# A change to a kernel

A Trainium2 kernel in raw Bass. Each change is traced through the code before it is run; then its result is given, and at the end why.

## The inputs

From the reference program:

~~~python
D_MODEL = 1024
BATCH = 1
SEQ = 256
DEPTH = 2
GRID_W = 64
CTX_LEN = 256
HEAD_DIM = 64
ATTN_WIDTH = D_MODEL // 2
N_Q_HEADS = ATTN_WIDTH // HEAD_DIM
N_KV_HEADS = N_Q_HEADS // 4
GQA_GROUP = N_Q_HEADS // N_KV_HEADS
KV_WIDTH = N_KV_HEADS * HEAD_DIM
POOL_WINDOWS = (2, 4, 8, 16)
N_POOL_GROUPS = len(POOL_WINDOWS)
POOL_WIDTH = D_MODEL // 4
POOL_GROUP = POOL_WIDTH // N_POOL_GROUPS
N_FOURIER_GROUPS = 4
FOURIER_WIDTH = D_MODEL // 4
FOURIER_GROUP = FOURIER_WIDTH // N_FOURIER_GROUPS
MIX_WIDTH = ATTN_WIDTH + POOL_WIDTH + FOURIER_WIDTH
Q_END = ATTN_WIDTH
K_END = Q_END + KV_WIDTH
KV_END = K_END + KV_WIDTH
POOL_END = KV_END + POOL_WIDTH
IN_WIDTH = POOL_END + FOURIER_WIDTH
D_FF = -(-8 * D_MODEL // (3 * 256)) * 256
Q_BLOCK = 128
ROPE_THETA = 10000.0
EPS = 1e-6
DEPTH_2 = 1
D_MIX = D_MODEL
D_ATT = D_MIX // 2
ATT_HEAD_DIM = 64
ATT_HEADS = D_ATT // ATT_HEAD_DIM
D_MLSTM = D_MIX - D_ATT
MLSTM_HEADS = 4
MLSTM_HEAD_DIM = D_MLSTM // MLSTM_HEADS
def setup_inputs(seed=0):
    out = dict(first_inputs(seed))
    for name, value in second_inputs(seed + 1).items():
        if name != "x":
            out[name + "_2"] = value
    return out
def setup_inputs(seed=0):
    import zlib
    import numpy as np
    out = dict(_drawn_inputs(seed))
    spreads = {}
    factors = {'b_ada': 2.732,
     'g_mix': 4.772,
     'g_ffn': 2.847,
     'q_gain': 8.0,
     'k_gain': 8.0,
     'pool_scale': 6.508,
     'b_ada_2': 3.596,
     'norm1_g_2': 8.0,
     'conv_b_2': 64.0,
     'attn_out_g_2': 8.0,
     'mlstm_out_g_2': 8.0,
     'norm2_g_2': 8.0,
     'b_rg_2': 8.0,
     'b_re_2': 34.337,
     'norm_f_g_2': 8.755}
    for name, (base, spread) in spreads.items():
        noise = np.random.default_rng([zlib.crc32(name.encode()), seed]).standard_normal(out[name].shape)
        drawn = base * np.exp(spread * noise) if base else spread * noise
        out[name] = jnp.asarray(drawn.astype(out[name].dtype))
    for name, factor in factors.items():
        out[name] = (out[name] * factor).astype(out[name].dtype)
    return out
~~~

## The kernel

This version passes the check below. Parts that the changes do not touch are left out, as marked.

~~~python
import numpy as np
import concourse.bass as bass
from concourse import mybir
F32 = mybir.dt.float32
F32R = mybir.dt.float32r
BF16 = mybir.dt.bfloat16
I32 = mybir.dt.int32
U32 = mybir.dt.uint32
ALU = mybir.AluOpType
ACT = mybir.ActivationFunctionType
AX = mybir.AxisListType
D = 1024
KT = 8
NEG = -1.0e30
EPS = 1e-6
HALF = 11
# ... lines 17 to 23 left out
V_N1, V_N2, V_NF, V_CW, V_CB, V_AG, V_MG = 56, 64, 72, 80, 112, 120, 124
# ... lines 25 to 27 left out
S_ID, S_BD, S_COS, S_SIN = 0, 128, 256, 512
S_END = 768
B_R2, B_TRI, B_TRIT, B_SLT, B_IOTA, B_FREQ, B_MOD, B_PICK, B_PMOD = 0, 128, 384, 512, 640, 896, 897, 1025, 1281
B_END = 1282
# ... lines 32 to 95 left out
KB = 1024
BASE = 16512
SLOTS = 8
# ... lines 99 to 101 left out
        self.slot, self.landed, self.fill, self.used, self.after = slot, landed, fill, None, None
class Ring:
    def __init__(self, n):
        self.n, self.i, self.held, self.counts, self.inside, self.loads = n, 0, set(), [0] * n, [None] * n, []
    def plan(self, fill, hold=False, parts=1):
        while self.i % self.n in self.held:
            self.i += 1
        k = self.i % self.n
        self.i += 1
        if hold:
            self.held.add(k)
        self.counts[k] += 16 * parts
        load = Load(k, self.counts[k], fill)
        load.after, self.inside[k] = self.inside[k], load
        self.loads.append(load)
        return load
class Tile:
    def __init__(self, parts, n, N, pair=None):
        self.parts, self.n, self.N, self.out, self.pair, self.bank, self.after = parts, n, N, None, pair, None, None
def fm(ap, k):
    return ap.rearrange("p (k n) -> p k n", k=k)
def block_program(nc, A):
    def sem(name):
        return nc.alloc_semaphore(name)
    def at(name, shape, dt, off):
        return nc.alloc_sbuf_tensor_at(name, shape, dt, offset=BASE + off)
    oX, oH, oG, oR, oZ, oS, oW = 0, 16 * KB, 48 * KB, 92 * KB, 156 * KB, 176 * KB, 176 * KB + 9888
    o2 = oG + 16 * KB
    XT = at("XT", [128, KT, 512], F32, oX)
# ... lines 131 to 135 left out
    WH = [at(f"WH{i}", [128, HALF, 128], F32R, oW + i * 11264) for i in range(2)]
    WL = [at(f"WL{i}", [128, HALF, 128], F32R, oW + i * 11264 + 5632) for i in range(2)]
    QT = at("QT", [128, 4, 512], F32, oZ)
    KTr = at("KTr", [128, 512], F32, oZ + 8 * KB)
    Z = at("Z", [128, 4, 640], F32, oZ + 10 * KB)
    TMP = [at(f"TMP{i}", [128, 512], F32, oZ + 2 * KB * i) for i in range(8)]
    RES = at("RES", [128, S_END], F32, oS)
    ONES = at("ONES", [128, 128], F32, oS + 3072)
    VEC = at("VEC", [128, 304], F32, oS + 3584)
# ... lines 145 to 147 left out
    ST = at("ST", [128, 48], F32, oS + 8640)
    EB = at("EB", [128, 8], F32, oS + 8832)
# ... lines 150 to 162 left out
    PT = [at(f"PT{i}", [128, 4, 256], F32, oH + 24 * KB + 4 * KB * i) for i in range(2)]
    M2H = at("M2H", [128, 8, 256], F32R, oG)
    M2L = at("M2L", [128, 8, 256], F32R, oG + 8 * KB)
    QKM = at("QKM", [128, 8, 259], F32, o2)
    QK2 = at("QK2", [128, 8, 256], F32, o2 + 8320)
    TWO = at("TWO", [128, B_END], F32, o2 + 16512)
    GI = at("GI", [4, 256], F32, o2 + 23712)
# ... lines 170 to 176 stand in the diff
    KA = at("KA", [128, 4, 256], F32, oZ + 4 * KB)
    VA = at("VA", [128, 2, 512], F32, oZ + 8 * KB)
    VM = at("VM", [128, 2, 512], F32, oZ + 12 * KB)
    OM = at("OM", [128, 4, 256], F32, oZ + 16 * KB)
    ZU = [XT[:, 0, 256:512], at("ZU1", [128, 256], F32, oG + 2 * KB)[:, :]]
    RT2 = [at(f"RTA{j}", [128, 256], F32, oG + KB * j) for j in range(2)]
# ... lines 183 to 191 stand in the diff
    RB = at("RB", [128, 36], F32, oZ + 16 * KB + 1152)
    RT = at("RT", [128, 1700], F32, oZ)
    INTS = at("INTS", [128, 32], I32, oZ + 6912)
# ... lines 195 to 208 left out
    HT = [at(f"HT{i}", [128, 4, 32], F32, oH + 26 * KB + 512 * i) for i in range(2)]
# ... lines 210 to 215 left out
    PS = [nc.alloc_psum_tensor(f"ps{i}", [128, 512], F32) for i in range(8)]
    ident = RES[:, S_ID:S_BD]
# ... lines 218 to 221 left out
    d_ring = [sem(f"d_ring{k}") for k in range(SLOTS)]
    d_res, d_vec, d_wp, d_two, d_wr, d_out = (sem(n) for n in ("d_res", "d_vec", "d_wp", "d_two", "d_wr", "d_out"))
    s_init, s_vt, s_xt, s_x0, s_sc = (sem(n) for n in ("s_init", "s_vt", "s_xt", "s_x0", "s_sc"))
    s_amm, s_at, s_atr, s_mod = (sem(n) for n in ("s_amm", "s_at", "s_atr", "s_mod"))
    s_sqa, s_sqd, s_sum, s_ln, s_rstd, s_sg, s_t, s_affa, s_affp, s_hh, s_hl = (
# ... lines 227 to 242 stand in the diff
    ring = Ring(SLOTS)
    def token_load(name):
        return ring.plan(lambda e, k: e.dma_start(R[k][:, :].rearrange("p (a d) -> p a d", a=2),
# ... lines 246 to 255 left out
    def out_load(src, c0):
        lo, hi = pair_rows(src)
        rest = src[512:1024].rearrange("(k p) n -> p k n", p=128)
        def fill(e, k):
            dst = fm(R[k][:, :], 8)
            e.dma_start(dst[0:64, 0:4, :], lo[:, :, c0:c0 + 256]).then_inc(d_ring[k], 16)
            e.dma_start(dst[64:128, 0:4, :], hi[:, :, c0:c0 + 256]).then_inc(d_ring[k], 16)
            e.dma_start(dst[:, 4:8, :], rest[:, :, c0:c0 + 256]).then_inc(d_ring[k], 16)
        return ring.plan(fill, parts=3)
    def const_load(name, n):
        return ring.plan(lambda e, k: e.dma_start(R[k][:, 0:n], A[name]).then_inc(d_ring[k], 16), hold=True)
    tiles, ada = [], []
# ... lines 268 to 276 left out
    def plan_tiles(src, cols, N, fill=0, each=8):
# ... lines 278 to 287 left out
        def fill(e, k):
            dst = R[k][:, :].rearrange("p (k h n) -> p k h n", k=8, h=2)
            for g in range(2):
                e.dma_start(dst[:, :, g, :], v[:, :, g, 128 * j:128 * j + 128]).then_inc(d_ring[k], 16)
        load = ring.plan(fill, parts=2)
        for x in range(2):
            tiles.append(Tile([(load, 128 * x, 8)], 128, N, pair=x))
        load.used = (s_wl, len(tiles))
    tok = [token_load("x"), token_load("ctx")]
    for load in tok:
        load.used = (s_xt, 8)
    plan_ada(8)
    consts, first_of = [], {}
    for i in range(2):
        N = 512 if i == 0 else 256
# ... lines 303 to 316 left out
        for load in consts[i]:
# ... lines 318 to 324 left out
        ring.held = set()
        for half in range(2):
# ... lines 327 to 338 left out
            for c in range(4):
                pair = [(down_load(A["w_down"][i], HALF * half + k0, kn, 256 * c), kn) for k0, kn in ((0, 6), (6, 5))]
                for j in range(2):
                    tiles.append(Tile([(load, 128 * j, kn) for load, kn in pair], 128, N))
                    for load, _ in pair:
                        load.used = (s_wl, len(tiles))
# ... lines 345 to 351 stand in the diff
        if name == "g":
            load = column_load(A["w_in_2"][0], 3584, 8)
# ... lines 354 to 358 left out
            tiles.append(Tile([(load, 128 * (m % 2), 8)], 128, 256))
        load.used = (s_wl, len(tiles))
# ... lines 361 to 366 stand in the diff
            tiles[first_of["in", i] + j].out = (s_evi, 10 * i + j + 1)
    XR = {("out", 0): 0, ("down", 0, 0): 16, ("down", 0, 1): 32, ("out", 1): 48, ("down", 1, 0): 56, ("down", 1, 1): 64,
          "out2": 72}
    for key, n0 in XR.items():
# ... lines 371 to 392 left out
    for t, tile in enumerate(tiles):
        j = t - first_of["in2"]
        tile.bank = t % 4 if j < 0 else j if j < 4 else (j - 4) % 3 if j < N_IN2 else (j - N_IN2) % 4
        tile.after = last_in.get(tile.bank)
        last_in[tile.bank] = t
        if t < first_of["out2"]:
            last_in2 = dict(last_in)
# ... lines 400 to 403 left out
    one, two = "(a p) -> a p", "l (a p) -> (l a) p"
# ... lines 405 to 418 left out
        for dst, src in vector_rows[odd::2]:
# ... lines 420 to 464 left out
        load, k = ada[a], a % 8
# ... lines 466 to 480 left out
        elif b in (5, 8):
# ... lines 482 to 497 left out
        bias = VEC[:, col:col + 16].rearrange("p (g j) -> p g j", g=4).unsqueeze(3).to_broadcast([128, 4, 4, 3])
# ... lines 499 to 536 left out
    def act_norm(e, n, N, pooled, cols, shift, dst=None):
# ... lines 538 to 554 left out
    def dve_norm(e, n, N, scale, split=True, t0=None):
# ... lines 556 to 589 left out
    IN_ROOMS = more_rooms("WI", oG + 22 * KB, oG + 30 * KB)
    GU_ROOMS = more_rooms("WG", oG + 14 * KB, oG + 36 * KB)
# ... lines 592 to 606 stand in the diff
            n_dve += 1
# ... lines 608 to 621 left out
    def dve_high(e, t):
        if room[t][2]:
            e.wait_ge(s_mm, room[t][2])
        load, col, K = tiles[t].parts[0]
        e.wait_ge(d_ring[load.slot], load.landed)
# ... lines 627 to 632 stand in the diff
        for load, col, K in tiles[t].parts:
            e.wait_ge(d_ring[load.slot], load.landed)
            w, H = views(t, k0, load, col, K, room[t][0])
# ... lines 636 to 638 left out
    def dve_split(e, t):
        e.wait_ge(*high[t])
        k0 = 0
        for load, col, K in tiles[t].parts:
            w, H = views(t, k0, load, col, K, room[t][0])
            L = views(t, k0, load, col, K, room[t][1])[1]
            last = e.tensor_tensor(L, w, H.bitcast(F32), ALU.subtract)
            k0 += K
        last.then_inc(s_wl, 1)
# ... lines 648 to 654 left out
    bank_free = {}
    def pe_tile(e, t, xh, xl, ready, mid=None):
        tile, b = tiles[t], bank_of(t)
        n, N = tile.n, tile.N
# ... lines 659 to 674 left out
            last = e.matmul(b[0:n, 0:N], L[:, k, 0:n], xh(k, N), start=False, stop=(k == K - 1))
# ... lines 676 to 682 stand in the diff
            for j in range(4):
# ... lines 684 to 694 left out
    def pe_linear(e, t0, n, xh, xl, ready, after=None, mid=None):
        for j in range(n):
            if t0 not in fours:
                pe_tile(e, t0 + j, xh, xl, ready if j == 0 else None)
            elif j == 0:
                pe_four(e, t0, xh, xl, ready)
            elif j >= 4:
                pe_tile(e, t0 + j, xh, xl, None, None if mid is None else lambda: mid(j))
            if after is not None:
                after(j)
    def linear(split, e, t0, n, after=None, begun=0, then=None):
        for t in range(t0 + begun, t0 + 1):
            split(e, t)
# ... lines 708 to 718 stand in the diff
        linear(act_split, e, t0, n, after, begun, then)
    def dve_linear(e, t0, n, after=None, begun=0, then=None):
        linear(dve_split, e, t0, n, after, begun, then)
# ... lines 722 to 725 left out
    def dve_residual(e, t, key, i, j, gate, streams):
        e.wait_ge(s_mm, t + 1)
        for s in range(streams):
            sl = slice(256 * s, 256 * s + 256)
# ... lines 730 to 742 left out
        N = tiles[t].N
# ... lines 744 to 746 left out
        elif j in ROW_OF:
# ... lines 748 to 774 left out
        src, n = head_job(i, q)
# ... lines 776 to 789 left out
        e.activation(root, sums, ACT.Ln, bias=EB[0:128 if queries else 32, 0:1], scale=1.0 / 64).then_inc(s_kq, 1)
        e.wait_ge(s_kq, c + 1)
        e.activation(root, root, ACT.Exp, scale=-0.5).then_inc(s_kq, 1)
# ... lines 793 to 816 left out
        src, n = head_job(i, q)
        e.wait_ge(s_hbc, 3 * i + (q + 1) // 2 + 1)
        gain = VEC[:, V_QG + i:V_QG + i + 1] if q else VEC[:, V_KG + i:V_KG + i + 1]
# ... lines 820 to 888 left out
    def dve_in_end(e, i, j):
# ... lines 890 to 908 left out
        for a in fills_of(i, j):
# ... lines 910 to 934 stand in the diff
    def bank_out(i, b):
# ... lines 936 to 988 left out
        bank = PS[4 + m % 2]
# ... lines 990 to 1113 left out
    def pe_values2(e, m):
# ... lines 1115 to 1118 left out
        for lo, hi, n in ((0, 128, 1), (128, 256, 2)):
            for j in range(n):
                for g in range(2):
                    c = 128 * m + 64 * g
                    mm = e.matmul(PS[7][64 * g:64 * g + 64, lo:hi], VA[:, j, c:c + 64], PT2[g][:, j, lo:hi], start=(j == 0),
                                  stop=(j == n - 1))
                    if hi == 256 and j == 1:
                        mm.then_inc(s_pv, 1)
# ... lines 1127 to 1137 stand in the diff
            e.matmul(PS[4 + m // 2][:, c], bd, SQ[m // 2][:, c], start=True, stop=True).then_inc(s_hnm, 1)
    def act_roots_a(e):
        for x in range(2):
            e.wait_ge(s_hnm, 4 + 2 * x + 2)
            e.activation(SQ[x][:, :], PS[4 + x][:, :], ACT.Ln, bias=EB[:, 0:1], scale=1.0 / 64).then_inc(s_hln, 1)
        for x in range(2):
            e.wait_ge(s_hln, x + 1)
            e.activation(SQ[x][:, :], SQ[x][:, :], ACT.Exp, scale=-0.5).then_inc(s_hex, 1)
# ... lines 1146 to 1150 left out
    def dve_out_copy(e, o, bank, scale=None):
# ... lines 1152 to 1161 left out
    def dve_out(e, o, bank, m, lo, scale=None):
# ... lines 1163 to 1242 left out
        N, g = tiles[t].N, 11 * (2 * i + half) + m
# ... lines 1244 to 1256 left out
        N, g = tiles[t].N, 11 * (2 * i + half) + m
# ... lines 1258 to 1266 left out
        def ready(k):
            return (s_hl, 8 * n + k + 1)
        return ready
    def mixed(i):
        def ready(k):
            return (s_gl, (5 + k if k < 4 else 2 + 2 * k) if i == 0 else 17 + k)
        return ready
    def gated(i, half):
        def ready(k):
            return (s_fl, 11 * (2 * i + half) + k + 1)
        return ready
    def waiting(e, ready):
        return lambda k: e.wait_ge(*ready(k))
    GAP = {1: tuple(range(42, 48)), 2: tuple(range(48, 54)), 3: tuple(range(66, 72))}
    def pe_layer(e, i):
        N = 512 if i == 0 else 256
# ... lines 1283 to 1305 left out
        N, ns = (512, 2) if i == 0 else (256, 1)
        t0 = first_of["in", i]
# ... lines 1308 to 1340 left out
        N, ns = (512, 2) if i == 0 else (256, 1)
        t0 = first_of["in", i]
# ... lines 1343 to 1403 left out
        for q, (c, src) in enumerate(((c1, ang), (c2, rr), (c3, rr))):
# ... lines 1405 to 1422 left out
    def act_copy2(e, j):
# ... lines 1424 to 1427 left out
        src = bank_of(t)[:, 0:256]
        if name == "qa":
            e.activation(QA[:, m, :], src, ACT.Copy, scale=0.125).then_inc(s_evi, 1)
        elif name == "ka":
            e.activation(KA[:, m, :], src, ACT.Copy).then_inc(s_evi, 1)
        elif name in ("va", "v"):
            q = ROWS2[j]
            if q >= 2:
# ... lines 1436 to 1442 stand in the diff
            e.activation(QK2[:, c, :], src, ACT.Identity, bias=VEC[:, V_CB + c:V_CB + c + 1],
                         scale=VEC[:, V_CW + 24 + c:V_CW + 24 + c + 1]).then_inc(s_cv, 1)
# ... lines 1445 to 1454 left out
    def act_silu2(e, h):
        e.wait_ge(s_cvt, 6 * h + 6)
        for c in (h, 4 + h):
            e.activation(QK2[:, c, :], QK2[:, c, :], ACT.Silu).then_inc(s_cvs, 1)
    def pe_rows2(e, j):
        q = ROWS2[j]
        e.wait_ge(*tiles[first_of["in2"] + j].out)
# ... lines 1462 to 1467 stand in the diff
    def dve_rows2(e, j):
        q = ROWS2[j]
        e.wait_ge(s_ztr, 10 + q + 1)
        e.tensor_copy((VA if q < 4 else VM)[:, :, 128 * (q % 4):128 * (q % 4) + 128],
                      PS[3][:, 0:256].rearrange("p (a n) -> p a n", n=128)).then_inc(s_z, 1)
# ... lines 1473 to 1477 left out
    def pe_rotary2(e, m):
# ... lines 1479 to 1484 left out
        for x, src in enumerate((QA, KA)):
            last = e.matmul(PS[3][:, 256 * x:256 * x + 256], TWO[:, B_R2:B_R2 + 128], src[:, m, :], start=True, stop=True)
        last.then_inc(s_rp, 1)
    def dve_rotary2(e, m):
        e.wait_ge(s_rp, 6 + m + 1)
        e.wait_ge(s_cs, 2)
        for x, src in enumerate((QA, KA)):
# ... lines 1492 to 1498 stand in the diff
            pe_turn2(e, j - 11)
        if j in (13, 15, 17, 19):
            pe_values2(e, (j - 13) // 2)
        if 5 <= j < 9:
# ... lines 1503 to 1512 stand in the diff
            act_exp2(e, j - 9)
# ... lines 1514 to 1517 left out
        if j == 13:
# ... lines 1519 to 1533 stand in the diff
            for h in range(4):
# ... lines 1535 to 1540 stand in the diff
            dve_taps(e, j)
# ... lines 1542 to 1550 left out
            dve_gate_scan(e)
# ... lines 1552 to 1564 stand in the diff
    def dve_mixed2(e, m, src):
        e.wait_ge(s_m2h, m + 1)
# ... lines 1567 to 1582 stand in the diff
        e.wait_ge(s_mla, 1)
        e.activation(ab, ab, ACT.Exp, scale=-1.0).then_inc(s_mla, 1)
        e.wait_ge(s_mla, 2)
        e.activation(ab, ab, ACT.Ln, bias=ONES[0:4, 0:1]).then_inc(s_mla, 1)
    def act_gate_exps(e):
# ... lines 1588 to 1605 stand in the diff
        e.scalar_tensor_tensor(lf, GF[:, :], 0.0, ab, ALU.min, ALU.subtract).then_inc(s_mld, 1)
        e.wait_ge(s_mld, 1)
        for c in range(2):
            sl = slice(128 * c, 128 * c + 128)
            e.tensor_tensor_scan(cum[:, sl], ones4, lf[:, sl], 0.0, ALU.mult, ALU.add).then_inc(s_mld, 1)
# ... lines 1611 to 1617 left out
    def dve_gate_rest(e):
        e.wait_ge(s_mld, 6)
        e.tensor_tensor_scan(mm_[:, 128:256], bb[:, 128:256], bb[:, 128:256], S1[:, 0:1], ALU.max, ALU.max).then_inc(s_mld, 1)
        e.wait_ge(s_mld, 7)
        e.tensor_scalar(nm, mm_, -1.0, None, ALU.mult).then_inc(s_mld, 1)
# ... lines 1623 to 1734 stand in the diff
        dve_norm(e, 4, 256, one_scale(4, 8, V_N1), t0=first_of["in2"])
# ... lines 1736 to 1747 stand in the diff
            dve_square(e, 5, k, 256)
# ... lines 1749 to 1755 stand in the diff
        n = int(np.prod(shape))
# ... lines 1757 to 1781 left out
    LOADS = 6
    def expert_view(b, j):
        src = w_src[(0, 1, 0, 1, 2, 2)[j]]
# ... lines 1785 to 1789 left out
        src, kn = expert_view(b, j)
        load = ring.plan(lambda e, k: e.dma_start(fm(R[k][:, :], kn), src).then_inc(d_ring[k], 16))
        load.used = (X0.used, LOADS * b + j + 1)
# ... lines 1793 to 1807 left out
        for c0, n, wn, bn in ((0, 4, "w_rg_2", "b_rg_2"), (4, 32, "w_re_2", "b_re_2")):
# ... lines 1809 to 2024 left out
        slot, count, value = X.rooms[LOADS * b + j]
# ... lines 2026 to 2193 left out
    with nc.Block() as block:
# ... lines 2195 to 2239 left out
        def _(e):
            pool_mixer_weights(e, 0)
            pool_norm(e, 0, lambda k: MOD[:, 0, k, 1:2])
            pool_mixer_weights(e, 1)
# ... lines 2244 to 2249 stand in the diff
        def _(e):
            for load in tok:
# ... lines 2252 to 2260 stand in the diff
                e.dma_start(A["out"][0][128 * a:128 * a + 128, :], OUT[:, a, :]).then_inc(d_out, 16)
            e.wait_ge(d_out, 32)
# ... lines 2263 to 2291 left out
~~~

## The check

Each version is built for the chip and then run in the instruction-level simulator with its race detector on. The run must end, and the outputs must be finite and agree with the reference within bounds. A version can fail by a data race, a semaphore race, a deadlock, NaN or inf, wrong values, a read of memory that it has not written, or a refusal by the build. The simulator fills memory that was never written with NaN and refuses most reads of bytes that still belong to an earlier tile. The race detector takes semaphore waits and drains, with what follows from them, as order. Queue order serves between TensorE's matmuls and transposes, except in the row-tile case below; on another engine it does not order a compute instruction's write after an earlier compute instruction's read, whatever the distance. It also counts as data races, when nothing orders them, two engines on one PSUM bank and 32-partition quadrant, reads included; two matmuls from different row tiles of one tiling mode into one bank and quadrant; and two Pool instructions in which different Q7 cores both read or both write the same 16 partitions, the cores being counted from each operand's start partition. A wait on an engine's compute instruction covers its earlier compute instructions. Most reads of SBUF or PSUM bytes last written under another tensor's name are refused, padding included.

## Change 1, to the kernel above

~~~diff
--- before.py
+++ after.py
@@ -170,7 +170,7 @@
     GF = at("GF", [4, 256], F32, o2 + 24736)
     BG = at("BG", [4, 2], F32, o2 + 25760)
     SEL = at("SEL", [4, 4, 128], F32, o2 + 25792)
-    BC = at("BC", [128, 2, 4], F32, o2 + 27840)
+    BC = at("BC", [128, 16], F32, o2 + 27840)
     S1 = at("S1", [4, 1], F32, o2 + 27904)
     POSI = at("POSI", [128, 256], I32, oZ + 11 * KB)
     QA = at("QA", [128, 4, 256], F32, oZ)
@@ -183,9 +183,14 @@
     P2 = [at(f"PB{j}", [128, 256], F32, oG + (4 + j) * KB) for j in range(4)]
     PT2 = [at(f"PTB{j}", [128, 2, 256], F32, oG + (8 + 2 * j) * KB) for j in range(2)]
     SQ = [at(f"SQ{j}", [128, 512], F32, oG + (12 + 2 * j) * KB) for j in range(2)]
-    WT, QW, KW, SWt, DN = (at(n, [128, 4, 256], F32, oH + 9 * KB + 4 * KB * j)
-                           for j, n in enumerate(("WT", "QW", "KW", "SWt", "DN")))
-    CN = [at(f"CN{j}", [128, 256], F32, oH + (29 + j) * KB)[:, :] for j in range(3)] + [XT[:, 0, 256:512]]
+    WT = at("WT", [128, 4, 256], F32, oZ)
+    SWt = at("SWt", [128, 4, 256], F32, oZ + 4 * KB)
+    QW = at("QW", [128, 4, 128], F32, oZ + 8 * KB)
+    KW = at("KW", [128, 4, 128], F32, oZ + 10 * KB)
+    CN = at("CN", [128, 4, 129], F32, oG + 4 * KB)
+    HN = at("HN", [128, 4, 2, 128], F32, oG + 12 * KB)
+    DN = at("DN", [128, 4, 256], F32, o2)
+    JK = XT[:, 0, 256:512]
     AO = [XT[:, 1 + p, 256:512] for p in range(4)]
     H2 = at("H2", [128, 8, 256], F32, o2)
     WR = at("WR", [128, 8, 36], F32, oZ + 16 * KB)
@@ -227,16 +232,17 @@
         sem(n) for n in ("s_sqa", "s_sqd", "s_sum", "s_ln", "s_rstd", "s_sg", "s_t", "s_affa", "s_affp", "s_hh", "s_hl"))
     s_wh, s_wl, s_mm, s_xr = (sem(n) for n in ("s_wh", "s_wl", "s_mm", "s_xr"))
     s_evi, s_ztr, s_z = (sem(n) for n in ("s_evi", "s_ztr", "s_z"))
-    s_hsq, s_hnm, s_hln, s_hex, s_hnd, s_rp, s_kdc, s_rope = (
-        sem(n) for n in ("s_hsq", "s_hnm", "s_hln", "s_hex", "s_hnd", "s_rp", "s_kdc", "s_rope"))
-    s_sco, s_msk, s_max, s_ex, s_rcp, s_nrm, s_tn, s_pt, s_pv = (
-        sem(n) for n in ("s_sco", "s_msk", "s_max", "s_ex", "s_rcp", "s_nrm", "s_tn", "s_pt", "s_pv"))
+    s_hsq, s_hnm, s_hln, s_hex, s_hnd, s_rp, s_rope = (
+        sem(n) for n in ("s_hsq", "s_hnm", "s_hln", "s_hex", "s_hnd", "s_rp", "s_rope"))
+    s_sco, s_max, s_ex, s_rcp, s_nrm, s_tn, s_pt, s_pv = (
+        sem(n) for n in ("s_sco", "s_max", "s_ex", "s_rcp", "s_nrm", "s_tn", "s_pt", "s_pv"))
     s_ot, s_gh, s_gl, s_mx, s_dm = (sem(n) for n in ("s_ot", "s_gh", "s_gl", "s_mx", "s_dm"))
     s_silu, s_gu, s_fh, s_fl = (sem(n) for n in ("s_silu", "s_gu", "s_fh", "s_fl"))
     s_tab, s_cs, s_cv, s_cvs, s_gt, s_ao, s_m2h, s_m2l, s_mla, s_mld, s_mlp = (
         sem(n) for n in ("s_tab", "s_cs", "s_cv", "s_cvs", "s_gt", "s_ao", "s_m2h", "s_m2l", "s_mla", "s_mld", "s_mlp"))
     s_rtp, s_rta, s_rtd, s_zero, s_close, s_g2, s_rs, d_nf = (
         sem(n) for n in ("s_rtp", "s_rta", "s_rtd", "s_zero", "s_close", "s_g2", "s_rs", "d_nf"))
+    s_mc, s_mn, s_num, s_hq, s_hr, s_hf, s_mt = (sem(n) for n in ("s_mc", "s_mn", "s_num", "s_hq", "s_hr", "s_hf", "s_mt"))
     s_cvt, s_warm, s_wd = sem("s_cvt"), sem("s_warm"), sem("s_wd")
     s_kq, s_hbc, s_hpk = sem("s_kq"), sem("s_hbc"), sem("s_hpk")
     s_ints, s_join, s_fsq, s_fr, s_fo = (sem(n) for n in ("s_ints", "s_join", "s_fsq", "s_fr", "s_fo"))
@@ -345,7 +351,9 @@
     first_of["in2"] = len(tiles)
     pieces = [("qa", m) for m in range(4)] + [("ka", m) for m in range(4)] + [("va", m) for m in range(4)] + [("g", 0)]
     for h in range(4):
-        pieces += [(n, h) for n in (("q", "v", "k", "o") if h < 3 else ("q", "k", "v", "o"))]
+        pieces += [(n, h) for n in ("q", "v", "k")]
+    pieces += [("o", h) for h in range(4)]
+    third = ring.plan(None, hold=True, parts=0)
     column_of = {"qa": 0, "ka": 512, "va": 1024, "q": 1536, "k": 2048, "v": 2560, "o": 3072}
     halves = {}
     for j, (name, m) in enumerate(pieces):
@@ -361,6 +369,8 @@
     N_IN2 = len(pieces)
     first_of["out2"] = len(tiles)
     plan_tiles(A["w_out_2"][0], [128 * m for m in range(8)], 256)
+    third.used = (s_mm, first_of["out2"] + 3)
+    ring.held = set()
     N_TILES = len(tiles)
     for i in range(2):
         for j in range(10):
@@ -592,15 +602,20 @@
     IN2_ROOMS = more_rooms("WJ", oG + 8 * KB, oG + 16 * KB)
     fours = {first_of["in", 0]: IN_ROOMS, first_of["in", 1]: IN_ROOMS, first_of["gu", 0, 0]: GU_ROOMS,
              first_of["gu", 1, 0]: GU_ROOMS, first_of["in2"]: IN2_ROOMS}
-    room, pair, users = {}, 0, [0, 0]
+    W3 = (at("W3H", [128, 8, 128], F32R, oR + 8 * KB * third.slot), at("W3L", [128, 8, 128], F32R, oR + 8 * KB * third.slot + 4 * KB))
+    fours[first_of["out2"]] = [None, (at("WOH", [128, 8, 128], F32R, oH), at("WOL", [128, 8, 128], F32R, oH + 4 * KB))]
+    in_turn = [(WH[0], WL[0]), (WH[1], WL[1]), W3]
+    room, x, users = {}, 0, [0, 0, 0]
+    first_third = first_of["in2"] + 4
     for t in range(N_TILES):
-        if t - 2 in fours or t - 3 in fours:
-            t0 = t - 2 if t - 2 in fours else t - 3
+        t0 = t - 2 if t - 2 in fours else t - 3 if t - 3 in fours else None
+        if t0 is not None and fours[t0][t - t0 - 2] is not None:
             room[t] = (*fours[t0][t - t0 - 2], t0)
-        else:
-            room[t] = (WH[pair], WL[pair], users[pair])
-            users[pair] = t + 1
-            pair = 1 - pair
+            continue
+        x = 2 if t == first_third else x % (3 if first_third < t < first_of["out2"] + 3 else 2)
+        room[t] = (*in_turn[x], users[x])
+        users[x] = t + 1
+        x += 1
     high, n_act, n_dve = {}, 0, 0
     for t in range(N_TILES):
         if t - 2 in fours or t - 3 in fours:
@@ -627,6 +642,8 @@
         w, H = views(t, 0, load, col, K, room[t][0])
         e.tensor_copy(H, w).then_inc(s_wd, 1)
     def act_split(e, t):
+        if t == first_third:
+            e.wait_ge(*third.after.used)
         if room[t][2]:
             e.wait_ge(s_mm, room[t][2])
         k0 = 0
@@ -676,7 +693,9 @@
         last.then_inc(s_mm, 1)
     def pe_four(e, t0, xh, xl, ready):
         for j in range(4):
-            if tiles[t0 + j].after is not None:
+            if t0 + j in bank_free:
+                e.wait_ge(*bank_free[t0 + j])
+            elif tiles[t0 + j].after is not None:
                 e.wait_ge(*tiles[tiles[t0 + j].after].out)
         for k in range(8):
             ready(k)
@@ -708,11 +727,15 @@
         done = max(begun, 1)
         for j in range(n):
             ahead = j + 1 if t0 not in fours else j + 4 if j < 2 else j + 1
+            if t0 == first_of["in2"]:
+                ahead = j + 4 if j < 3 else j + 2
             while done < min(ahead + 1, n):
                 split(e, t0 + done)
                 done += 1
             if j == n - 1 and then is not None:
                 split(e, then)
+            if j >= n - 2 and t0 == first_of["in2"]:
+                split(e, first_of["out2"] + j - n + 2)
             if after is not None:
                 after(j)
     def act_linear(e, t0, n, after=None, begun=0, then=None):
@@ -910,25 +933,6 @@
             dve_fill(e, a)
         if j == 9:
             dve_rows(e, i, 9)
-    def act_head_norms(e, n0, jobs, mean):
-        for q, (src, n, sq, bank, waits) in enumerate(jobs):
-            for w in waits:
-                e.wait_ge(*w)
-            e.activation(sq[:, 0:n], src, ACT.Square).then_inc(s_hsq, 1)
-        for q, (src, n, sq, bank, waits) in enumerate(jobs):
-            e.wait_ge(s_hnm, n0 - 6 + q + 1)
-            e.activation(sq[:, 0:n], PS[bank][:, 0:n], ACT.Ln, bias=EB[:, 0:1], scale=mean).then_inc(s_hln, 1)
-        for q, (src, n, sq, bank, waits) in enumerate(jobs):
-            e.wait_ge(s_hln, n0 - 12 + q + 1)
-            e.activation(sq[:, 0:n], sq[:, 0:n], ACT.Exp, scale=-0.5).then_inc(s_hex, 1)
-    def pe_head_norms(e, n0, jobs, red):
-        for q, (src, n, sq, bank, waits) in enumerate(jobs):
-            e.wait_ge(s_hsq, n0 + q + 1)
-            e.matmul(PS[bank][:, 0:n], red, sq[:, 0:n], start=True, stop=True).then_inc(s_hnm, 1)
-    def dve_head_norms(e, n0, jobs, gain):
-        for q, (src, n, sq, bank, waits) in enumerate(jobs):
-            e.wait_ge(s_hex, n0 - 12 + q + 1)
-            e.scalar_tensor_tensor(src, src, gain(q), sq[:, 0:n], ALU.mult, ALU.mult).then_inc(s_hnd, 1)
     A_LAYER, A_STREAM, A_KEYS = (0, 0, 1), (0, 1, 0), (4, 2, 4)
     def stats(v):
         return ST[:, 3 * (v % 16):3 * (v % 16) + 3]
@@ -1127,11 +1131,12 @@
     def act_out2(e, m):
         e.wait_ge(s_pv, 24 + 2 * m + 2)
         e.activation(AO[m], PS[7][:, 0:256], ACT.Copy).then_inc(s_ao, 1)
-    def act_squares_a(e):
+    def pool_squares_a(e):
         for m in range(4):
             e.wait_ge(s_ao, m + 1)
-            e.activation(SQ[m // 2][:, 256 * (m % 2):256 * (m % 2) + 256], AO[m], ACT.Square).then_inc(s_hsq, 1)
+            e.tensor_tensor(SQ[m // 2][:, 256 * (m % 2):256 * (m % 2) + 256], AO[m], AO[m], ALU.mult).then_inc(s_hsq, 1)
     def pe_sums_a(e):
+        e.wait_ge(s_mld, 12)
         for m in range(4):
             e.wait_ge(s_hsq, 10 + m + 1)
             c = slice(256 * (m % 2), 256 * (m % 2) + 256)
@@ -1436,7 +1441,7 @@
                 e.wait_ge(s_ztr, 10 + (q - 1 if q < 4 else q))
             e.activation(ZU[q % 2 if q < 4 else 0], src, ACT.Copy).then_inc(s_evi, 1)
         elif name == "o":
-            e.activation(OM[:, m, :], src, ACT.Sigmoid).then_inc(s_evi, 1)
+            e.activation(OM[:, m, :], src, ACT.Copy).then_inc(s_evi, 1)
         else:
             n, c = conv_of[j]
             e.activation(QKM[:, c, 3:259], src, ACT.Copy).then_inc(s_cv, 1)
@@ -1462,6 +1467,8 @@
         e.wait_ge(*((s_z, 10 + q) if q else (s_rope, 54)))
         if q == 5:
             e.wait_ge(s_mld, 10)
+        elif q == 7:
+            e.wait_ge(s_mla, 14)
         for a in range(2):
             last = e.transpose(PS[3][:, 128 * a:128 * a + 128], ZU[q % 2 if q < 4 else 0][:, 128 * a:128 * a + 128], ident)
         last.then_inc(s_ztr, 1)
@@ -1492,7 +1499,13 @@
             if m:
                 e.wait_ge(s_rope, 30 + 3 * (2 * m + x - 1))
             dve_rope(e, 10 + 2 * m + x, src[:, m, :], src[:, m, :], PS[3][:, 256 * x:256 * x + 256], cos2, sin2, RT2[x])
+    STAGE1, STAGE2, STAGE3 = (22, 23, 24, 26), (23, 24, 25, 27), (24, 25, 26, 28)
     def pe_in2_end(e, j):
+        if j == 18:
+            pe_gate_columns(e)
+            pe_decay(e)
+        elif j == 19:
+            pe_inter(e)
         if 0 <= j - 9 < 8:
             pe_scores2(e, j - 9)
         if 0 <= j - 11 < 8:
@@ -1503,10 +1516,14 @@
             pe_rotary2(e, j - 5)
         if j - 1 in ROWS2:
             pe_rows2(e, j - 1)
-        if j == 17:
-            pe_gate_columns(e)
-        elif j == 22:
+        if j == 21:
             pe_sums_a(e)
+        if j in STAGE1:
+            pe_weighted(e, STAGE1.index(j))
+        if j in STAGE2:
+            pe_state(e, STAGE2.index(j))
+        if j in STAGE3:
+            pe_heads(e, STAGE3.index(j))
     def act_in2_end(e, j):
         act_copy2(e, j)
         if 0 <= j - 9 < 8:
@@ -1519,15 +1536,26 @@
             act_gates(e)
         elif j == 17:
             act_gate_exps(e)
-        elif j == 21:
-            act_squares_a(e)
+        elif j == 19:
+            act_decay(e)
+        elif j == 22:
+            act_roots_a(e)
+        if j in STAGE2:
+            act_state(e, STAGE2.index(j))
+        if j == 21:
+            act_silu2(e, 0)
+            act_silu2(e, 1)
         elif j == 23:
-            act_roots_a(e)
-        elif j == 25:
-            for m in range(4):
-                act_mixed2(e, m, AO[m], (s_hnd, 10 + m + 1))
-        if j in (16, 20, 24, 27):
-            act_silu2(e, (16, 20, 24, 27).index(j))
+            act_silu2(e, 2)
+        elif j == 26:
+            act_silu2(e, 3)
+        if j in (25, 26, 27):
+            act_head_squares(e, j - 25)
+        if j == 27:
+            act_head_roots(e, 0, 3)
+        elif j == 28:
+            e.wait_ge(s_evi, 40)
+            e.activation(OM[:, :, :], OM[:, :, :], ACT.Sigmoid).then_inc(s_mla, 1)
     def dve_in2_end(e, j):
         if j == 5:
             e.memset(QKM[:, :, 0:3], 0.0).then_inc(s_tab, 1)
@@ -1535,6 +1563,8 @@
                 e.tensor_scalar(SEL[:, h, :], ONES[0:4, :], ident[0:4, h:h + 1], None, ALU.mult).then_inc(s_tab, 1)
         if 6 <= j < 10:
             dve_rotary2(e, j - 6)
+        if j == 18:
+            dve_gate_columns(e)
         if j - 1 in ROWS2:
             dve_rows2(e, j - 1)
         if j in conv_of:
@@ -1552,13 +1582,23 @@
         elif j == 16:
             dve_gate_rest(e)
         elif j == 18:
-            dve_gate_columns(e)
+            dve_decay(e)
         elif j == 24:
             dve_norms_a(e)
+        elif j == 25:
+            for m in range(4):
+                e.wait_ge(s_hnd, 10 + m + 1)
+                e.tensor_copy(M2H[:, m, :], AO[m]).then_inc(s_m2h, 1)
         elif j == 26:
             for m in range(4):
                 dve_mixed2(e, m, AO[m])
-    heads_m = [(DN[:, h, :], 256, SWt[:, h, :], (5, 6, 7, 0)[h], [(s_mld, 29 + 3 * h)]) for h in range(4)]
+        if j in STAGE1:
+            dve_weighted(e, STAGE1.index(j))
+        if j == 28:
+            for h in range(3):
+                dve_head_scale(e, h)
+        if j in STAGE3:
+            dve_heads(e, STAGE3.index(j))
     def act_mixed2(e, m, src, done):
         e.wait_ge(*done)
         e.activation(M2H[:, m, :], src, ACT.Copy).then_inc(s_m2h, 1)
@@ -1567,16 +1607,6 @@
         e.tensor_tensor(M2L[:, m, :], src, M2H[:, m, :].bitcast(F32), ALU.subtract).then_inc(s_m2l, 1)
     ab, cum, mm_ = (XT[0:4, 5 + j, 256:512] for j in range(3))
     lf, bb, em, nm, wi = ab, GI[:, :], GF[:, :], ab, cum
-    def ml_bank(x):
-        return PS[(4 + x) % 8]
-    def ml_free(x):
-        if x <= 12:
-            return (s_mld, 10 + x)
-        if x <= 20:
-            h = (x - 13) // 2
-            return (s_mld, 23 + h) if (x - 13) % 2 else (s_mla, 14 + h)
-        h = (x - 21) // 3
-        return ((s_mld, 29 + 3 * h), (s_mla, 18 + h), (s_mld, 27 + 3 * h))[(x - 21) % 3]
     def act_gates(e):
         e.wait_ge(s_gt, 2)
         e.activation(ab, GF[:, :], ACT.Abs).then_inc(s_mla, 1)
@@ -1588,18 +1618,28 @@
         e.wait_ge(s_mld, 9)
         e.activation(em, em, ACT.Exp, scale=-1.0).then_inc(s_mla, 1)
         e.activation(wi[:, 0:128], mm_[:, 128:256], ACT.Exp, bias=S1[:, 0:1], scale=-1.0).then_inc(s_mla, 1)
-    def act_mlstm(e):
+    def act_decay(e):
         for h in range(4):
-            e.wait_ge(s_mld, 11 + 3 * h)
+            e.wait_ge(s_mld, 11 + h // 2)
             for c in range(2):
                 sl = slice(128 * c, 128 * c + 128)
-                e.activation(WT[:, h, sl], WT[:, h, sl], ACT.Exp, bias=BC[:, c, h:h + 1]).then_inc(s_mla, 1)
-        for h in range(4):
-            e.wait_ge(s_mlp, 14 + 2 * h)
-            e.activation(CN[h], ml_bank(13 + 2 * h)[:, 0:256], ACT.Copy).then_inc(s_mla, 1)
-        for h in range(4):
-            e.wait_ge(s_mlp, 22 + 2 * h)
-            e.activation(DN[:, h, :], ml_bank(22 + 3 * h)[:, 0:256], ACT.Abs).then_inc(s_mla, 1)
+                e.activation(WT[:, h, sl], WT[:, h, sl], ACT.Exp, bias=BC[:, 4 * c + h:4 * c + h + 1]).then_inc(s_mla, 1)
+    def act_state(e, h):
+        e.wait_ge(s_mc, h + 1)
+        e.activation(CN[:, h, :], PS[3][:, 256:385], ACT.Copy).then_inc(s_mla, 1)
+    def act_head_squares(e, h):
+        e.wait_ge(s_num, 5 * h + 5)
+        if h:
+            e.wait_ge(s_hq, 2 * h)
+        for c in range(2):
+            e.activation(JK[:, 128 * c:128 * c + 128], HN[:, h, c, :], ACT.Square, accum_out=ST[:, 8 + 2 * h + c:9 + 2 * h + c])\
+                .then_inc(s_hq, 1)
+    def act_head_roots(e, h0, h1):
+        ss, n0 = ST[:, 8 + 2 * h0:8 + 2 * h1], 2 if h0 else 0
+        e.wait_ge(s_hq, 2 * h1)
+        e.activation(ss, ss, ACT.Ln, bias=EB[:, 0:1], scale=1.0 / 128).then_inc(s_hr, 1)
+        e.wait_ge(s_hr, n0 + 1)
+        e.activation(ss, ss, ACT.Exp, scale=-0.5).then_inc(s_hr, 1)
     def dve_gate_sums(e):
         ones4 = ONES[0:4, 0:128]
         e.wait_ge(s_mla, 3)
@@ -1623,112 +1663,125 @@
         e.tensor_tensor(em, cum, mm_, ALU.add).then_inc(s_mld, 1)
     def dve_gate_columns(e):
         e.wait_ge(s_mlp, 1)
-        e.tensor_copy(BC[:, :, :], PS[3][:, 0:8].rearrange("p (c h) -> p c h", c=2)).then_inc(s_mld, 1)
+        e.tensor_copy(BC[:, :], PS[3][:, 0:16]).then_inc(s_mld, 1)
+    def dve_decay(e):
+        for x in range(2):
+            e.wait_ge(s_mlp, 2 + x)
+            e.tensor_tensor(WT[:, 2 * x:2 * x + 2, :].rearrange("p h (c n) -> p (h c) n", c=2),
+                            PS[4 + x][:, :].rearrange("p (b n) -> p b n", n=128),
+                            TWO[:, B_TRIT:B_TRIT + 128].unsqueeze(1).to_broadcast([128, 4, 128]), ALU.add).then_inc(s_mld, 1)
     K_SCALE = float(128 ** -0.5)
-    def dve_mlstm(e):
+    def dve_weighted(e, h):
+        e.wait_ge(s_mlp, 6 + 2 * h)
+        e.wait_ge(s_mla, 7 + 2 * h)
+        e.tensor_tensor(QW[:, h, :], QK2[:, h, 128:256], PS[6][:, 128 * h:128 * h + 128], ALU.mult).then_inc(s_mld, 1)
+        e.tensor_scalar(KW[:, h, :], PS[7][:, 256:384], WT[:, h, 127:128], K_SCALE, ALU.mult, ALU.mult).then_inc(s_mld, 1)
+        e.scalar_tensor_tensor(SWt[:, h, :], PS[7][:, 0:256], K_SCALE, WT[:, h, :], ALU.mult, ALU.mult).then_inc(s_mld, 1)
+    def dve_heads(e, h):
+        d, bound = ST[:, 2 * h:2 * h + 2], BC[:, 8:16].rearrange("p (c h) -> p c h", c=2)[:, :, h]
+        e.wait_ge(s_mn, h + 1)
+        e.scalar_tensor_tensor(d, PS[5][:, 256:258], -1.0, PS[5][:, 256:258], ALU.mult, ALU.max).then_inc(s_num, 1)
+        e.wait_ge(s_num, 5 * h + 1)
+        e.tensor_tensor(d, d, bound, ALU.max).then_inc(s_num, 1)
+        e.wait_ge(s_num, 5 * h + 2)
+        e.reciprocal(d, d).then_inc(s_num, 1)
+        e.wait_ge(s_num, 5 * h + 3)
+        for c in range(2):
+            e.tensor_scalar(HN[:, h, c, :], PS[5][:, 128 * c:128 * c + 128], ST[:, 2 * h + c:2 * h + c + 1], None, ALU.mult)\
+                .then_inc(s_num, 1)
+    def dve_head_scale(e, h):
+        e.wait_ge(s_hr, 2 if h < 3 else 4)
+        for c in range(2):
+            e.tensor_scalar(HN[:, h, c, :], HN[:, h, c, :], ST[:, 8 + 2 * h + c:9 + 2 * h + c], None, ALU.mult).then_inc(s_hf, 1)
+    TURN_BANK = (4, 6, 7, 5)
+    def dve_gated(e, h):
+        e.wait_ge(s_mt, h + 1)
+        e.wait_ge(s_mla, 18)
+        e.scalar_tensor_tensor(DN[:, h, :], PS[TURN_BANK[h]][:, 0:256], VEC[:, V_MG + h:V_MG + h + 1], OM[:, h, :], ALU.mult,
+                               ALU.mult).then_inc(s_mld, 1)
+    def pe_gate_columns(e):
+        e.wait_ge(s_mla, 5)
+        e.wait_ge(s_z, 15)
+        for x, src in enumerate((bb, em)):
+            for c in range(2):
+                last = e.transpose(PS[3][:, 8 * x + 4 * c:8 * x + 4 * c + 4], src[:, 128 * c:128 * c + 128], ident[0:4, 0:4])
+        last.then_inc(s_mlp, 1)
+    def pe_decay(e):
+        e.wait_ge(s_mld, 8)
+        e.wait_ge(s_tab, 17)
+        e.wait_ge(s_ex, 64)
         for h in range(4):
-            x = 1 + 3 * h
-            e.wait_ge(s_mlp, 2 + 3 * h)
-            e.tensor_tensor(WT[:, h, :].rearrange("p (c n) -> p c n", c=2), ml_bank(x)[:, 0:256].rearrange("p (c n) -> p c n", c=2),
-                            TWO[:, B_TRIT:B_TRIT + 128].unsqueeze(1).to_broadcast([128, 2, 128]), ALU.add).then_inc(s_mld, 1)
-            e.wait_ge(s_mlp, 3 + 3 * h)
-            e.wait_ge(s_cvs, 2 * h + 1)
-            e.tensor_tensor(QW[:, h, 0:128], QK2[:, h, 128:256], ml_bank(x + 1)[:, 0:128], ALU.mult).then_inc(s_mld, 1)
-            e.wait_ge(s_mlp, 4 + 3 * h)
-            e.wait_ge(s_mla, 7 + 2 * h)
-            e.tensor_scalar(KW[:, h, 0:128], ml_bank(x + 2)[:, 0:128], WT[:, h, 127:128], K_SCALE, ALU.mult, ALU.mult)\
-                .then_inc(s_mld, 1)
+            mm = e.matmul(PS[4 + h // 2][:, 256 * (h % 2):256 * (h % 2) + 256], SEL[:, h, :], nm, start=True, stop=True)
+            if h % 2:
+                mm.then_inc(s_mlp, 1)
+    def pe_inter(e):
+        e.wait_ge(s_pt, 64)
         for h in range(4):
-            e.wait_ge(s_mlp, 15 + 2 * h)
-            e.wait_ge(s_mla, 7 + 2 * h)
-            e.scalar_tensor_tensor(SWt[:, h, :], ml_bank(14 + 2 * h)[:, 0:256], K_SCALE, WT[:, h, :], ALU.mult, ALU.mult).then_inc(s_mld, 1)
-        for h in range(4):
-            d = DN[:, h, :]
-            e.wait_ge(s_mla, 18 + h)
-            e.wait_ge(s_mlp, 23 + 2 * h)
-            e.tensor_tensor(d, ml_bank(23 + 3 * h)[:, 0:256], d, ALU.max).then_inc(s_mld, 1)
-            e.wait_ge(s_mld, 27 + 3 * h)
-            e.reciprocal(d, d).then_inc(s_mld, 1)
-            e.wait_ge(s_mld, 28 + 3 * h)
-            e.tensor_tensor(d, ml_bank(21 + 3 * h)[:, 0:256], d, ALU.mult).then_inc(s_mld, 1)
-    def ml_first(x):
-        b = (4 + x) % 8
-        if b >= 4:
-            return {5: (s_hln, 2), 6: (s_pt, 64), 7: (s_ao, 4)}[b]
-        return (s_z, 18) if b == 3 else tiles[last_in2[b]].out
-    def pe_gate_columns(e):
-        e.wait_ge(s_mld, 4)
-        e.wait_ge(s_z, 15)
+            last = e.matmul(PS[6][:, 128 * h:128 * h + 128], SEL[:, h, :], wi[:, 0:128], start=True, stop=True)
+        last.then_inc(s_mlp, 1)
+    def pe_weighted(e, h):
+        e.wait_ge(*((s_mld, 12 + 3 * h) if h else (s_ao, 4)))
+        e.wait_ge(s_cvs, 2 * h + 2)
         for c in range(2):
-            last = e.transpose(PS[3][:, 4 * c:4 * c + 4], bb[:, 128 * c:128 * c + 128], ident[0:4, 0:4])
+            sl = slice(128 * c, 128 * c + 128)
+            last = e.matmul(PS[7][:, sl], QK2[:, 4 + h, sl], QK2[:, h, sl], start=True, stop=True)
         last.then_inc(s_mlp, 1)
-    def pe_mlstm(e):
-        for h in range(4):
-            x = 1 + 3 * h
-            for q in range(3):
-                e.wait_ge(*(ml_free(x + q - 8) if x + q >= 8 else ml_first(x + q)))
-                if q == 0:
-                    if h == 0:
-                        e.wait_ge(s_mld, 8)
-                        e.wait_ge(s_tab, 17)
-                    e.matmul(ml_bank(x)[:, 0:256], SEL[:, h, :], nm, start=True, stop=True).then_inc(s_mlp, 1)
-                elif q == 1:
-                    e.wait_ge(s_mla, 5)
-                    e.matmul(ml_bank(x + 1)[:, 0:128], SEL[:, h, :], wi[:, 0:128], start=True, stop=True).then_inc(s_mlp, 1)
-                else:
-                    e.wait_ge(s_cvs, 8)
-                    e.transpose(ml_bank(x + 2)[:, 0:128], QK2[:, 4 + h, 0:128], ident).then_inc(s_mlp, 1)
-        for h in range(4):
-            x = 13 + 2 * h
-            e.wait_ge(*ml_free(x - 8))
-            e.wait_ge(s_mld, 13 + 3 * h)
-            e.wait_ge(s_z, 18)
-            e.matmul(ml_bank(x)[:, 0:128], KW[:, h, 0:128], VM[:, 0, 128 * h:128 * h + 128], start=True, stop=True)
-            e.matmul(ml_bank(x)[:, 128:256], KW[:, h, 0:128], ONES[:, :], start=True, stop=True).then_inc(s_mlp, 1)
-            e.wait_ge(*ml_free(x - 7))
-            for c in range(2):
-                sl = slice(128 * c, 128 * c + 128)
-                last = e.matmul(ml_bank(x + 1)[:, sl], QK2[:, 4 + h, sl], QK2[:, h, sl], start=True, stop=True)
-            last.then_inc(s_mlp, 1)
-        for h in range(4):
-            x = 21 + 3 * h
-            for q in range(3):
-                e.wait_ge(*ml_free(x + q - 8))
-            e.wait_ge(s_mld, 23 + h)
-            e.wait_ge(s_mla, 14 + h)
-            bn, bden, be = (ml_bank(x + q) for q in range(3))
-            for c in range(2):
-                sl = slice(128 * c, 128 * c + 128)
-                e.matmul(bn[:, sl], VM[:, c, 128 * h:128 * h + 128], SWt[:, h, sl], start=True, stop=(c == 0))
-            e.matmul(bn[:, 128:256], CN[h][:, 0:128], QW[:, h, 0:128], start=False, stop=True)
-            for c in range(2):
-                sl = slice(128 * c, 128 * c + 128)
-                e.matmul(bden[:, sl], ONES[:, :], SWt[:, h, sl], start=True, stop=(c == 0))
-            e.matmul(bden[:, 128:256], CN[h][:, 128:256], QW[:, h, 0:128], start=False, stop=True).then_inc(s_mlp, 1)
-            e.wait_ge(s_mla, 4)
-            e.matmul(be[:, 0:256], SEL[:, h, :], em, start=True, stop=True).then_inc(s_mlp, 1)
+        e.transpose(PS[7][:, 256:384], QK2[:, 4 + h, 0:128], ident).then_inc(s_mlp, 1)
+    def pe_state(e, h):
+        e.wait_ge(s_mld, 14 + 3 * h)
+        e.wait_ge(s_z, 17 if h == 0 else 18)
+        if h:
+            e.wait_ge(s_mla, 13 + h)
+        e.matmul(PS[3][:, 256:384], KW[:, h, :], VM[:, 0, 128 * h:128 * h + 128], start=True, stop=True)
+        e.matmul(PS[3][:, 384:385], KW[:, h, :], ONES[:, 0:1], start=True, stop=True).then_inc(s_mc, 1)
+    def pe_heads(e, h):
+        e.wait_ge(s_mld, 15 + 3 * h)
+        e.wait_ge(s_mla, 14 + h)
+        e.wait_ge(*((s_num, 5 * h) if h else (s_hln, 2)))
+        for c in range(2):
+            sl = slice(128 * c, 128 * c + 128)
+            e.matmul(PS[5][:, sl], SWt[:, h, sl], VM[:, c, 128 * h:128 * h + 128], start=True, stop=(c == 0))
+            if c:
+                e.matmul(PS[5][:, sl], QW[:, h, :], CN[:, h, 0:128], start=False, stop=True)
+        for c in range(2):
+            sl = slice(128 * c, 128 * c + 128)
+            last = e.matmul(PS[5][:, 256 + c:257 + c], SWt[:, h, sl], ONES[:, 0:1], start=True, stop=(c == 0))
+            if c:
+                last = e.matmul(PS[5][:, 257:258], QW[:, h, :], CN[:, h, 128:129], start=False, stop=True)
+        last.then_inc(s_mn, 1)
+    def pe_head_turn(e, h):
+        e.wait_ge(s_hf, 2 * h + 2)
+        for c in range(2):
+            last = e.transpose(PS[TURN_BANK[h]][:, 128 * c:128 * c + 128], HN[:, h, c, :], ident)
+        last.then_inc(s_mt, 1)
     def mixed2(k):
         return (s_m2l, k + 1)
     def pe_second(e):
         pe_linear(e, first_of["in2"], N_IN2, hh, hl, waiting(e, normed(4)), lambda j: pe_in2_end(e, j))
-        pe_mlstm(e)
-        pe_head_norms(e, 14, heads_m, ONES[:, :])
-        pe_linear(e, first_of["out2"], 8, lambda k, N: M2H[:, k, :], lambda k, N: M2L[:, k, :], waiting(e, mixed2),
+        def ready(k):
+            if k == 1:
+                for h in range(3):
+                    pe_head_turn(e, h)
+            elif k == 5:
+                pe_head_turn(e, 3)
+            e.wait_ge(*mixed2(k))
+        bank_free[first_of["out2"] + 3] = (s_mla, 17)
+        pe_linear(e, first_of["out2"], 8, lambda k, N: M2H[:, k, :], lambda k, N: M2L[:, k, :], ready,
                   lambda j: late(j, lambda k: pe_sum(e, 5, k, 256)))
     def act_second(e):
         act_split(e, first_of["in2"] + 1)
         act_rstd(e, 4, 256, 4)
         act_norm(e, 4, 256, False, 256, lambda k: MOD[:, 2, k, V2:V2 + 1])
         act_linear(e, first_of["in2"], N_IN2, lambda j: act_in2_end(e, j), begun=4)
-        act_mlstm(e)
-        act_head_norms(e, 14, heads_m, 1.0 / 128)
+        act_head_squares(e, 3)
+        act_head_roots(e, 3, 4)
         for h in range(4):
-            act_mixed2(e, 4 + h, DN[:, h, :], (s_mld, 39 + h))
+            act_mixed2(e, 4 + h, DN[:, h, :], (s_mld, 25 + h))
         def add(k):
             if k % 2 == 0:
                 x_done(e, "out2", k, 1)
             act_square(e, 5, k, 256)
-        act_linear(e, first_of["out2"], 8, add)
+        act_linear(e, first_of["out2"], 8, add, begun=4)
         act_rstd(e, 5, 256, 5)
         act_norm(e, 5, 256, False, 256, lambda k: MOD[:, 2, 24 + k, V2:V2 + 1], H2)
     def dve_second(e):
@@ -1736,12 +1789,18 @@
         for t in range(first_of["in2"] + 1, first_of["in2"] + 4):
             dve_split(e, t)
         dve_linear(e, first_of["in2"], N_IN2, lambda j: dve_in2_end(e, j), begun=4)
-        dve_mlstm(e)
-        dve_head_norms(e, 14, heads_m, lambda q: VEC[:, V_MG + q:V_MG + q + 1])
-        for h in range(4):
-            e.wait_ge(s_hnd, 14 + h + 1)
-            e.tensor_tensor(DN[:, h, :], DN[:, h, :], OM[:, h, :], ALU.mult).then_inc(s_mld, 1)
+        t2 = first_of["out2"]
+        dve_high(e, t2 + 2)
+        dve_high(e, t2 + 3)
+        for h in range(3):
+            dve_gated(e, h)
+        dve_head_scale(e, 3)
+        for h in range(3):
             dve_mixed2(e, 4 + h, DN[:, h, :])
+        dve_gated(e, 3)
+        dve_mixed2(e, 7, DN[:, 3, :])
+        dve_split(e, t2 + 2)
+        dve_split(e, t2 + 3)
         def add(k):
             if k % 2:
                 x_done(e, "out2", k, 1)
@@ -1749,7 +1808,7 @@
         def after(j):
             dve_residual(e, first_of["out2"] + j, "out2", 2, j, 16, 1)
             add(j)
-        dve_linear(e, first_of["out2"], 8, after)
+        dve_linear(e, first_of["out2"], 8, after, begun=4)
         dve_norm(e, 5, 256, one_scale(5, 32, V_N2), split=False)
     used_columns = [0]
     def small(*shape):
@@ -2244,6 +2303,7 @@
             pool_norm(e, 1, lambda k: MOD[:, 0, 24 + k, 1:2])
             pool_norm(e, 2, lambda k: MOD[:, 1, k, 1:2])
             pool_second(e)
+            pool_squares_a(e)
             pool_router(e)
             when_crowded(e, lambda e: None)
         @block.sync
@@ -2252,9 +2312,10 @@
                 load.fill(e, load.slot)
             load_vectors(e, 1)
             for load in ring.loads[2:]:
-                if load.after is not None:
+                if load.fill is not None and load.after is not None:
                     e.wait_ge(*load.after.used)
-                load.fill(e, load.slot)
+                if load.fill is not None:
+                    load.fill(e, load.slot)
             when_crowded(e, sp_extras)
             for a in range(2):
                 e.wait_ge(s_fo, 4 * a + 4)
~~~

### Trace

1. The hunks, in order.
- BC grows to [128,16] at o2+27840.
- WT, SWt, QW and KW move to oZ+0, +4, +8 and +10 KB. CN goes to oG+4 KB, HN to oG+12 KB, DN to o2. JK is XT row 0.
- Semaphores: s_kdc and s_msk go; s_mc, s_mn, s_num, s_hq, s_hr, s_hf and s_mt come.
- Second block pieces become q,v,k per head and four "o" last. A ring slot `third` is held with no fill.
- Weight rooms: W3 in that slot, WOH/WOL at oH, and out2 joins `fours`.
- `act_split`, `pe_four` and `linear` gain waits and a longer lookahead.
- Head norms are deleted. Attention squares move to Pool.
- OM is a Copy first, with Sigmoid at j=28.
- The mLSTM is staged into in2's tail through STAGE1/2/3, on PS[3] to PS[7], with new counts for s_mlp, s_mla and s_mld.
- `dve_heads` and its relatives keep per-query statistics in ST and read PS[5].
- out2 interleaves the head transposes. Sync skips a fill of None.

2. Space. BC is 64 bytes: 27840+64 = 27904, where S1 starts. CN is 4·129·4 = 2064 bytes, from oG+4096 to oG+6160. HN is 4 KB and ends at oG+16 KB = o2. No new tensor reaches outside its region.

3. Pieces. 4+4+4+1+12+4 = 29, so j runs 0..28. "v" stands at j=14, 17, 20, 23 and "o" at 25..28. The evictions on s_evi are 20 from the layers, 8 for qa/ka, 4 for va, 4 for v and 4 for o, which gives 40. That matches `e.wait_ge(s_evi, 40)`.

4. Third room. Tile in2+4 takes W3, in2+5 WH[0], in2+6 WH[1], in2+7 W3. In2+28 takes W3 (index 2+24 mod 3 = 2), then out2+0 WH[0], out2+1 WH[1], out2+2 W3. Out2+3 takes WOH with user count t0, so its high copy waits until all in2 matmuls are done before writing oH. `third.used = (s_mm, first_of["out2"] + 3)` covers out2+2. On entry ACT runs `e.wait_ge(*third.after.used)`, and DVE follows through `high[t]`. Closed.

5. Lookahead. At j=5, tile 7 is split and waits for tile 4's matmul, already past. At j=27 and 28 both splitters do out2+0 and out2+1, so s_wl stays in tile order. DVE then does out2+2 and +3, and `begun=4` continues. DVE runs the low splits of out2+2 and +3 only after `dve_mixed2(e, 7, ...)`. Whether `pe_four` asks for the low halves before the k loop ends stands in left-out lines; the verdict does not rest on it.

6. Counts. s_mla: gates 1..3, exps 4 and 5, decay 6..13, states 14..17, sigmoid 18. s_mld: `dve_gate_rest` ends at 9, columns 10, decay 11 and 12, weighted 13+3h..15+3h up to 24, gated 25..28. s_mlp: columns 1, decay 2 and 3, inter 4, weighted 5+2h and 6+2h. Waits `(s_mld, 14 + 3 * h)`, `(s_mla, 7 + 2 * h)`, `(s_mlp, 6 + 2 * h)` and `(s_mld, 25 + h)` agree.

7. PSUM bank 3. Does `pe_state` collide with the row copies? State 0 at j=23 waits for s_z 17 (row q=6 copied). Row q=7 at j=24 waits for s_mla 14 (state 0 read). State 1 then waits for s_z 18, and later states wait for s_mla 13+h. Out2 tile 3 waits for s_mla 17. Closed.

8. Banks 4 to 7. Decay waits for s_ex 64. `pe_sums_a` waits for s_mld 12, the decay reads. Heads wait for s_hln 2 on bank 5, and afterwards for s_num 5h. Bank 6 waits for s_pt 64. Bank 7 waits for s_ao 4, then s_mld 12+3h, which is the previous head's SWt. The turns use 4, 6, 7 and later 5, after their readers. Closed.

9. Overlays. WT covers QA: the last scores are at j=16 and decay's s_mlp 2 comes from PE at j=18. QW/KW cover VA: values end at j=19 and the first write is at j=22, behind s_mlp 6. HN covers SQ: `dve_norms_a` reads SQ earlier on DVE, and queue order would not protect that, but `e.wait_ge(s_num, 5 * h + 3)` waits on a later DVE instruction and covers it. M2L[4+h] covers HN[h], written only after `dve_gated` waited for s_mt h+1. M2H[4..7] covers CN, written after s_mld 25, itself behind the last `pe_heads`. DN covers QKM: PE waited for s_cvs 8 before the turns, and the silus waited for the taps. Closed.

10. Stage liveness. PE `pe_weighted(3)` at j=26 wants s_cvs 8, given by ACT at j=26, after s_mm only. ACT squares 2 at j=27 want s_num 15, from DVE at j=26. DVE scaling at j=28 wants s_hr 2, from ACT at j=27. In out2, k=5 turns head 3 before waiting for s_m2l 6. `dve_gated(3)` gets s_mt 4 there, after s_m2l 5 lets k=4 pass. No cycle in the printed lines.

11. Mathematics of the heads. SWt as stationary gives [query, value]. QW with CN adds the state for chunk 1. Columns 256 and 257 hold the denominators. Each start=True clears bits in bank 5, but the earlier group is finished each time. BC[8+4c+h] is em by query, and `bound` picks c=0,1 for h. Closed.

12. Operand legality of the new DVE instructions. The QW product takes QK2 (SBUF) and PS[6]. SWt takes PS[7] and WT. `dve_gated` takes PSUM and OM. Decay takes PSUM and TWO. Then:
`e.scalar_tensor_tensor(d, PS[5][:, 256:258], -1.0, PS[5][:, 256:258], ALU.mult, ALU.max)`
Both tensor inputs lie in PSUM; the scalar is an immediate, so the exemption for pointer scalars does not apply. Page "PSUM — Partial Sum Buffer" of the Trainium skill allows a VectorE instruction at most one tensor input from PSUM and says that with two the chip reads the second as zeros without an error.

13. Does this rule damage the result if the instruction runs? It becomes max(-den, 0) in place of |den|. For positive den above `bound`, the divisor falls to `bound` and the head values grow. The later RMS norm is per query and head, so a per-query factor nearly cancels there, apart from EPS. A numerical effect might therefore be small, and this works against a wrong-value outcome. The old code avoided the form: it took |den| by an ACT Abs into DN and then a DVE max of PSUM with SBUF. The operand itself stays outside the hardware rule for every h, on every schedule.

14. Pool squares: AO and SQ are SBUF, and s_ao orders the reads. s_hsq passes to Pool after ACT's earlier counts. s_m2h passes from DVE to ACT behind s_mld 25. Closed.

15. Weighing. Rooms, counts, banks and overlays close on the printed waits. The one fault found is the two-PSUM-input `scalar_tensor_tensor` in `dve_heads`. It is independent of timing and met when the instruction is built. The Trainium skill does not say whether the builder checks it, so a pass or wrong values remain possible. The forecast is a refusal for an operand pair that the hardware rules do not allow.

Verdict before the run: the build refuses it (chance of passing: 30 in 100).

### Result

The version was refused by the build.

~~~text
AssertionError: scalar_tensor_tensor: in0 and in1 cannot both be in PSUM; an instruction reads at most one non-scalar input from PSUM (copy one to SBUF first)
  line 740, in linear: after(j)
  line 1791, in <lambda>: dve_linear(e, first_of["in2"], N_IN2, lambda j: dve_in2_end(e, j), begun=4)
  line 1601, in dve_in2_end: dve_heads(e, STAGE3.index(j))
  line 1683, in dve_heads: e.scalar_tensor_tensor(d, PS[5][:, 256:258], -1.0, PS[5][:, 256:258], ALU.mult, ALU.max).then_inc(s_num, 1)
~~~

## Trying a fix

Step 12 found this fault: the message's in0 and in1 are both `PS[5][:, 256:258]` in `dve_heads`, already at h = 0. Each of the two maxima needs one SBUF input: `bound` serves first, then `d`, so s_num still rises five per head.

~~~diff
--- before.py
+++ after.py
@@ -1681,7 +1681,7 @@
         d, bound = ST[:, 2 * h:2 * h + 2], BC[:, 8:16].rearrange("p (c h) -> p c h", c=2)[:, :, h]
         e.wait_ge(s_mn, h + 1)
-        e.scalar_tensor_tensor(d, PS[5][:, 256:258], -1.0, PS[5][:, 256:258], ALU.mult, ALU.max).then_inc(s_num, 1)
+        e.tensor_tensor(d, PS[5][:, 256:258], bound, ALU.max).then_inc(s_num, 1)
         e.wait_ge(s_num, 5 * h + 1)
-        e.tensor_tensor(d, d, bound, ALU.max).then_inc(s_num, 1)
+        e.scalar_tensor_tensor(d, PS[5][:, 256:258], -1.0, d, ALU.mult, ALU.max).then_inc(s_num, 1)
         e.wait_ge(s_num, 5 * h + 2)
         e.reciprocal(d, d).then_inc(s_num, 1)
~~~

max(-den, max(den, bound)) equals max(|den|, bound), with one PSUM input per instruction and unchanged counts. The earlier read of BC is ordered: s_mn follows PE's wait for s_mld 15+3h, past the column copy at 10. PS[5] stays held until s_num 5h+5. The remaining risk is a fault that the build refusal hid, such as a deadlock in left-out lines of `pe_four`, or a race in the new overlays. A pass is somewhat likelier than not. Chance of passing: 66 in 100.

The patched version passed the check.

The run confirms that the build accepts both patched lines and that counts, rooms and overlays pass in the simulator; the patched version was not run on a chip. The patch cures the fault: each of the two maxima now has one PSUM input and one SBUF input. It adds no wait or instruction and gives up nothing of the change, neither an overlap nor a stage.

## Why change 1 failed

The rule is in the assertion and also in the Trainium skill ("PSUM — Partial Sum Buffer"): a VectorE instruction takes at most one non-scalar input from PSUM. Naming one slice twice still makes two inputs.

Before the change, ScalarE formed the absolute value with an Abs from PSUM into `DN` in SBUF. The VectorE max then paired one PSUM operand with `d`, so each instruction kept to the rule.

On a chip. The build refuses this version, so no program exists and nothing reaches a chip.

The trace in hindsight. The forecast was right, and for the true cause. Step 12 decided it by listing the inputs of the new DVE instructions.

Step 10 is false where it says "after s_mm only": `act_silu2(e, 3)` also runs `e.wait_ge(s_cvt, 6 * h + 6)`, that is 24. The k piece of head 3 stands at j=24, before the silu at j=26, so no cycle follows from this.

Step 5 left the timing of the low halves in `pe_four` to left-out lines. The patched version, which keeps the same rooms, counts and stages, settles that doubt and the suspicions closed in steps 4 to 11 for the simulator. The message settles the doubt in step 15 about a builder check. Step 13's numerical estimate was never run.

To carry over. When a change gives a VectorE instruction two tensor inputs and one of them is a matmul result, check the memory of both: only one may be in PSUM, even if both name the same slice. A pointer scalar does not count.
